# A change to a kernel

A Trainium2 kernel in Tile. Each change is traced through the code before it is run; then its result is given, and at the end why.

## The inputs

From the reference program:

~~~python
D_MODEL = 1024
BATCH = 1
SEQ = 512
DEPTH = 1
DEC_BATCH = 8
DEC_SEQ = 8
PAST_LEN = 4096
PAGE_SIZE = 128
P_DIM = 256
H_A = 4
DH_A = 64
E_A = 2 * DH_A
H_R = 4
K_R = 128
V_R = 128
HGRN_CHUNK = 32
Q_BLOCK = 128
N_GROUPS = 4
EXPERTS_PER_GROUP = 4
N_EXPERTS = N_GROUPS * EXPERTS_PER_GROUP
TOP_K = 2
D_EXPERT = 256
ROPE_THETA = 10000.0
EPS = 1e-6
NEG_INF = -1e30
ATT_WIDTH = H_A * E_A
REC_WIDTH = H_R * V_R
IN_WIDTHS = (2 * H_A * DH_A, 2 * H_A * DH_A, H_A * E_A, H_R * K_R, H_R * K_R, H_R * V_R, H_R * V_R, D_MODEL, D_MODEL)
D_IN = sum(IN_WIDTHS)
kernel_name = 'diffattn_hgrn2_hmoe_hybrid_step'
~~~

The reference program's inputs, by name, type and shape:

~~~text
x_prompt: float32 [1, 512, 1024]
x_sample: float32 [8, 8, 1024]
p_prompt: float32 [1, 1, 512, 256]
p_sample: float32 [1, 8, 8, 256]
cache_k: float32 [1, 320, 128, 4, 2, 64]
cache_v: float32 [1, 320, 128, 4, 128]
state_hgrn: float32 [1, 8, 4, 128, 128]
page_table: int32 [8, 32]
g_mix: float32 [1, 1024]
w_in: float32 [1, 1024, 5632]
lam: float32 [1, 4, 64]
g_subln: float32 [1, 128]
lb_param: float32 [2, 512]
g_rec: float32 [1, 128]
w_branch_a: float32 [1, 512, 1024]
w_branch_r: float32 [1, 512, 1024]
w_out: float32 [1, 1024, 1024]
g_ffn: float32 [1, 1024]
w_route_group: float32 [1, 1024, 4]
b_route_group: float32 [1, 4]
w_route_expert: float32 [1, 1024, 16]
b_route_expert: float32 [1, 16]
w_exp_gate: float32 [1, 16, 1024, 256]
w_exp_up: float32 [1, 16, 1024, 256]
w_exp_down: float32 [1, 16, 256, 1024]
g_ple: float32 [1, 1024]
w_ple_gate: float32 [1, 1024, 1024]
w_ple: float32 [1, 256, 1024]
g_final: float32 [1024]
~~~

## The kernel

This version passes the check below. Parts that the changes do not touch are left out, as marked.

~~~python
from collections import defaultdict
from contextlib import ExitStack
import numpy as np
import concourse.bass as bass
import concourse.tile as tile
from concourse import mybir
F32 = mybir.dt.float32
F32R = mybir.dt.float32r
BF = mybir.dt.bfloat16
I32 = mybir.dt.int32
AF = mybir.ActivationFunctionType
ALU = mybir.AluOpType
AX = mybir.AxisListType
PSUM = bass.MemoryType.PSUM
D = 1024
SEQ = 512
NB = 8
T = 8
# ... lines 19 to 23 left out
H = 4
# ... lines 25 to 29 left out
NE = 16
# ... lines 31 to 86 left out
NV = 5
VW = 1
KA = 4
KG = 5
# ... lines 91 to 110 stand in the diff
    base = {"q": 0, "k": 512, "v": 1024, "qr": 1536, "fr": 2048, "ir": 2560, "gr": 3072, "ga": 3584, "gg": 4608}
    order = [("q", h) for h in range(4)]
    gates = [("ga", m) for m in range(8)] + [("gg", m) for m in reversed(range(8))]
    for x in ORDER:
        if isinstance(x, int):
            order, gates = order + gates[:x], gates[x:]
        else:
            order += [("k", x[1]), ("v", x[1])] if x[0] == "kv" else [(w, x[1]) for w in ("fr", "qr", "ir", "gr")]
# ... lines 119 to 131 left out
def wkey(tl):
    return ("e", tl) if tl < NE else ("f", tl - NE)
def _horder():
    r = []
    for tl in range(NE + 2):
        k, b = wkey(tl), wkey(tl - 1)
        now = [(*k, q) for q in range(4)] if tl <= NE else []
        then = [(*b, q) for q in (4, 5)] if tl else []
        r += now[:2] + then[:1] + now[2:] + then[1:]
    return r + [("pg", k) for k in range(8)]
HORDER = _horder()
class Event:
    def __init__(self):
        self.t = None
class Lane:
    def __init__(self, gen, prio, t=0.0):
        self.gen, self.prio, self.t, self.wait, self.done, self.eng = gen, prio, t, None, Event(), None
def _free(ap):
    return int(np.prod(ap.shape[1:]))
class Engine:
    def __init__(self, k, eng, cost):
        self.k, self.eng, self.cost, self.clk, self.last = k, eng, cost, 0.0, None
    def __getattr__(self, name):
        f = getattr(self.eng, name)
        def g(*a, **kw):
            lane = self.k.lane
            if "dma" in name:
                out = kw.get("out", a[0] if a else None)
# ... lines 160 to 162 left out
            else:
                hop = 0.0 if lane.eng is None else (0.0 if self is self.k.pe else 0.06) if lane.eng is self else HOP
# ... lines 165 to 197 left out
class Kern:
    def __init__(self, tc, a, o):
# ... lines 200 to 203 left out
        nc.raw = r
# ... lines 205 to 210 left out
        self.lanes, self.lane = [], None
        self.cap, self.used, self.bufs = {}, {}, {}
        self.sure, self.held = {"qkv": 2, "attn": 5, "hgrn": 3}, 0
    def spawn(self, gen, prio):
        l = Lane(gen, prio, self.lane.t if self.lane else 0.0)
        self.lanes.append(l)
        return l.done
    def run_lanes(self, until=None):
        while self.lanes if until is None else any(e.t is None for e in until):
            ok = [l for l in self.lanes if self.can(l)]
            if not ok:
                raise RuntimeError(f"lanes stuck: {[(l.gen.__name__, l.wait) for l in self.lanes]} {self.used}")
            now = [l for l in ok if l.t <= self.pe.clk]
            if now:
                l = min(now, key=lambda x: x.prio)
            else:
                l = min(ok, key=lambda x: x.t)
                self.pe.clk = l.t
            self.lane = l
            try:
                w = next(l.gen)
                l.wait = w
            except StopIteration:
                l.done.t = l.t
                self.lanes.remove(l)
            self.lane = None
    def can(self, l):
        w = l.wait
        if w is None:
            return True
        if isinstance(w, Event):
            if w.t is None:
# ... lines 243 to 245 left out
            return True
        if callable(w):
            return w() is not None
        return self.used[w[0]] + (w[1]() if callable(w[1]) else w[1]) <= self.cap[w[0]]
# ... lines 250 to 258 stand in the diff
        ev.t = self.lane.t
    def free(self, tag, n=1):
        self.used[tag] -= n
        assert self.used[tag] >= 0
    def take(self, tag):
        self.used[tag] += 1
        assert self.used[tag] <= self.cap[tag], tag
    def pool(self, st, name, tags, **kw):
        p = st.enter_context(self.tc.tile_pool(name=name, bufs=1, **kw))
        for k, v in tags.items():
            self.cap[k], self.used[k], self.bufs[k] = v, 0, v
            self.pools[k] = p
    def tl(self, tag, shape, dt=F32):
        self.n += 1
        self.take(tag)
        return self.pools[tag].tile(list(shape), dt, name=f"{tag}_{self.n}", tag=tag, bufs=self.bufs[tag])
    def f(self, dt=F32, w=NT):
        return self.tl("F", [128, w], dt)
    def t(self, pool, shape, dt=F32, tag=None):
        self.n += 1
        return pool.tile(list(shape), dt, name=f"{tag}_{self.n}", tag=tag)
    def small(self, shape, dt=F32, tag="sm"):
        self.n += 1
        w = int(np.prod(shape[1:]))
        return (self.pQ if w > 32 else self.pS).tile(list(shape), dt, name=f"{tag}_{self.n}", tag=f"{tag}{w}", bufs=8 if tag == "sm" and w <= 16 else 4 if tag == "oh" else 1 if tag in ("al", "w", "wx", "d") else 2)
    def cb(self, k):
        o, n = COFF[k]
        return (self.constc if k in CC else self.constb)[:, o:o + n]
    def aside(self, f):
        t, eng = self.lane.t, self.lane.eng
        f()
        e, self.lane.t, self.lane.eng = self.lane.t + HOP2, t, eng
        return e
    def split(self, hi, lo, src):
        self.nc.scalar.copy(hi, src)
        self.nc.vector.tensor_tensor(lo, src, hi.bitcast(F32), op=ALU.subtract)
    def rstd(self, ss, n, shape):
# ... lines 296 to 298 left out
        x, ti, y, tm = (self.pS.tile(list(shape), d, name=f"{t}_{self.n}", tag=f"{t}{w}", bufs=4)
# ... lines 300 to 306 left out
        for _ in range(3):
# ... lines 308 to 335 left out
    def setup_rest(self):
# ... lines 337 to 371 left out
        hg = self.t(self.pK, [128, 1], F32, "hgrec")
# ... lines 373 to 375 left out
    def lane_start(self):
# ... lines 377 to 379 left out
        ones = self.t(self.pK, [128, 128], F32, "ones")
        nc.raw.vector.memset(ones, 1.0)
        nc.raw.scalar.activation(self.small([128, 1]), ones[:, 0:1], AF.Exp)
        self.ones = ones
        self.xh, self.xl = [], []
        xr, ar = [], []
# ... lines 386 to 394 left out
        self.constb = self.t(self.pK, [128, ncb], F32, "constb")
# ... lines 396 to 458 left out
    def issue_w(self, j):
        i, c = j // 2, slice(j % 2 * 512, j % 2 * 512 + 512)
        raw = self.tl("raw", [128, 512])
# ... lines 462 to 475 left out
    def lane_wsplit(self):
        for i in range(60):
            yield self.wrev[2 * i]
            kind, j = CHUNKS[i]
            if kind != "out" or j not in HYS:
                yield ("hi", 1)
                yield ("lo", 1)
                hi, lo = self.tl("hi", [128, 1024], F32R), self.tl("lo", [128, 1024], F32R)
            else:
                yield self.midev
                yield ("Hy", 2)
                hi, lo = self.tl("Hy", [128, 1024], F32R), self.tl("Hy", [128, 1024], F32R)
# ... lines 488 to 494 left out
    def in_proj(self, i):
# ... lines 496 to 499 left out
        hi, lo = (x.rearrange("p (k c) -> p k c", k=8) for x in self.wsp[c])
        z, late = None, []
        gate = IN_ORDER[i][0] in ("gg", "ga")
        for n in range(2):
            yield ("in", 1)
            ps = self.tl("in", [128, 512])
# ... lines 506 to 640 left out
    def lane_attn(self):
# ... lines 642 to 648 left out
        for h in range(4):
            yield self.hev[h]
            for qb in range(4):
# ... lines 652 to 661 left out
                for c in range(2):
                    s = s2[c]
                    nc.vector.tensor_tensor(s[:, n - 128:n], s[:, n - 128:n], self.cb("causal"), op=ALU.add)
                    mx = self.small([128, 1])
# ... lines 666 to 787 left out
    def lane_values(self):
        nc = self.nc
        acc = self.tl("acc", [128, 4, 128])
# ... lines 791 to 822 left out
    def finish_batch(self, b):
        nc = self.nc
        ob = self.ob[b]
        on = self.small([128, 128])
        bm = self.small([64, 128])
        sm, sl = self.sm[b % 3], self.sl[b % 3]
        xm, xt = self.xm, self.small([128, 32])
# ... lines 830 to 890 left out
        self.at = [self.t(self.pR, [128, 128], F32, f"at{i}") for i in range(2)]
# ... lines 892 to 896 left out
    def split_y(self, b, h):
        yield ("H", 1)
        hl = self.tl("H", [128, 2, NT], F32R)
        y = self.y[b, h]
        if b:
            self.split(hl[:, 0], hl[:, 1], y)
        else:
            self.split(hl[:, 0, :SEQ], hl[:, 1, :SEQ], y[:, :SEQ])
            self.split(hl[:, 0, SEQ:], hl[:, 1, SEQ:], self.yas[:, h])
        self.free("F")
        self.ysp[b, h] = hl
        self.set(self.yev[b, h])
    def branches(self):
# ... lines 910 to 913 left out
        for b in (1, 0):
            for m in range(8):
                i = CH_AT["br", (1 - b) * 4 + m // 2]
                yield self.wev[2 * i + 1]
                hi, lo = (x.rearrange("p (m k c) -> p m k c", m=2, k=4)[:, m % 2] for x in self.wsp[i])
                yield self.gev[b, m]
                g, gr = self.gt[b, m], self.gt[1, m]
                for n in range(2):
                    tag = "in" if self.midev.t is None else ("in", "in", "sc")[bank % 3]
                    bank += 1
                    yield (tag, 1)
                    ps = self.tl(tag, [128, 512])
                    for k in range(4):
                        yield self.yev[b, k]
                        yh, yl = self.ysp[b, k][:, 0], self.ysp[b, k][:, 1]
                        nc.tensor.matmul(ps[:, :HALF], hi[:, k], yh[:, sl[n]], start=k == 0, stop=False)
                        nc.tensor.matmul(ps[:, :HALF], hi[:, k], yl[:, sl[n]], start=False, stop=False)
                        nc.tensor.matmul(ps[:, :HALF], lo[:, k], yh[:, sl[n]], start=False, stop=k == 3)
                    self.aside(lambda: nc.vector.scalar_tensor_tensor(g[:, sl[n]], g[:, sl[n]], 1.0, ps[:, :HALF], op0=ALU.add, op1=ALU.mult))
                    self.free(tag)
                if m % 2:
                    self.free("hi")
                    self.free("lo")
                if b == 0:
# ... lines 938 to 944 stand in the diff
                    self.free("F", 2)
                    self.mg.append((h, l))
                    self.mgev[m].t = e
                self.set(self.brev[8 * (1 - b) + m])
            self.free("H", 4)
    def rows_setup(self):
        nc, a = self.nc, self.a
        W = self.tt
# ... lines 953 to 962 left out
        nc.vector.tensor_copy(cbf[:, 1], self.ones)
# ... lines 964 to 972 left out
    def grow_load(self, i, tag):
        g = self.tl(tag, [128, D])
        e = self.aside(lambda: (self.nc.gpsimd if i else self.nc.sync).dma_start(g, self.a["grows"][i:i + 1, :].to_broadcast([128, D])))
        self.grow[i] = g
        return e
    def lane_route(self, i):
        nc = self.nc
        t0, n = TOK[i]
        for j in range(2):
# ... lines 982 to 985 left out
            xs = x1[:n, j * 512:j * 512 + 512]
            hT = self.f(w=512)
            self.aside(lambda: nc.scalar.activation(hT[:n], xs, AF.Square, accum_out=self.ssq[:n, i, j:j + 1]))
            yield ("F", 1)
# ... lines 990 to 996 stand in the diff
            yield ("aux", 1)
            p = self.tl("aux", (128, 4, 128))
            for k in range(4):
                nc.tensor.transpose(p[:, k, :n], xs[:, k * 128:k * 128 + 128], self.cb("ident")[:n, :n])
            nc.scalar.copy(hT.rearrange("p (k t) -> p k t", k=4)[:, :, :n], p[:, :, :n])
            self.free("aux")
            if j:
                def rstd():
                    ss = self.ssq[:n, i, 0:1]
                    nc.vector.tensor_tensor(ss, ss, self.ssq[:n, i, 1:2], op=ALU.add)
                    self.rr[i] = yield from self.rstd(ss, D, [n, 1])
                er = self.spawn(rstd(), self.lane.prio)
# ... lines 1009 to 1021 left out
        self.set(self.lgev[i])
# ... lines 1023 to 1028 left out
        if self.routed == 5:
            for c, n, i in ((0, 128, 4), (512, 64, 1)):
                nc.gpsimd.dma_start(self.hf_d[c:c + i * n, D:].rearrange("(i p) c -> p i c", i=i), self.rc[:n, c // 128:c // 128 + i])
            self.free("H")
    def lane_mdma(self):
        yield self.plev
        for i, key in enumerate(HORDER):
            if i < NMR + 2:
                yield self.wrev[min(119, MPACE[0] + int(i * MPACE[1]))]
            if key == ("f", 0, 0):
                yield self.ovev
                self.expert(0)
            if key == ("e", 8, 0):
                yield self.pwev
                yield ("H", 1)
                self.plt = self.tl("H", [128, 2, NT])
                self.hres = 0
# ... lines 1046 to 1065 stand in the diff
            self.set(self.xgev[tl])
            self.lane.t -= 1.5
    def lane_further(self, j):
        self.expert(j)
        for q in range(6):
            yield from self.mload(("f", j, q))
    def run(self):
        tc, nc = self.tc, self.nc
        EV = lambda n: [Event() for _ in range(n)]
        self.pools = {}
        self.go, self.kvgo, self.rbev, self.qev, self.newev, self.slev, self.slev2, self.ovev, self.kvend = EV(9)
        self.xev, self.wrev, self.wev, self.zev, self.kev, self.vev = EV(8), EV(120), EV(120), EV(44), EV(128), EV(128)
        self.xev1, self.hev, self.accev, self.finev, self.ptev = EV(10), EV(4), EV(NB), EV(NB), EV(4 * NB)
        self.cbev, self.midev, self.setev, self.inev, self.gatego, self.outev, self.plev, self.gapev, self.pwev, self.growev = EV(10)
# ... lines 1080 to 1086 stand in the diff
        self.gsev, self.gev, self.gt = EV(44), {(b, m): Event() for b in range(2) for m in range(8)}, {}
        self.yev, self.ysp = {(b, h): Event() for b in range(2) for h in range(4)}, {}
        self.grow, self.x1, self.routed, self.rr = {}, [], 0, {}
        self.mrev, self.mwev = defaultdict(Event), defaultdict(Event)
        self.mraw, self.mw, self.xg, self.xs, self.hid, self.pw = {}, {}, {}, {}, {}, {}
        self.xgev, self.xsev, self.hidev = EV(NTL), EV(NTL), EV(NTL)
        tiles = list(range(NE + 1))
        with ExitStack() as ctx:
            self.ctx = ctx
            ctx.enter_context(tc.manual_schedule())
            one = lambda st, name, **k: st.enter_context(tc.tile_pool(name=name, bufs=1, **k))
            self.pK, self.pS = one(ctx, "pK"), one(ctx, "pS")
            dram = one(ctx, "dr", space=bass.MemoryType.DRAM)
            self.hf_d = dram.tile([NT, D + 2], F32, name="hf_d")
            self.g_d = dram.tile([44, 128, NT], F32, name="g_d")
            self.y_d = dram.tile([NTL * 128, D], F32, name="y_d")
            self.pool(ctx, "pH", {"H": 8}, side="right")
            self.c1 = ExitStack()
            self.pool(ctx, "psA", {"in": 2, "sc": 2, "acc": 1, "aux": 3}, space=PSUM)
            self.ca, ck = ExitStack(), ExitStack()
            self.pJ = one(self.ca, "pJ")
            self.pool(self.ca, "pA", {**CAPS, "raw": 3, "hi": 2, "lo": 2})
            self.pR, self.pQ = one(ck, "pR"), one(ck, "pQ")
            self.pool(ck, "pKV", {"K": NK, "V": NV, "P": 1, "pt": 2, "ob": 2, "raw2": 3, "S": 5})
            mid, gap, alls = [self.inev], [], []
            lanes = [(self.lane_start(), 0), (self.lane_wdma(), 0), (self.lane_kv(), 0), (self.lane_setup(), 0),
# ... lines 1113 to 1117 left out
            for k, (g, w) in enumerate(lanes):
                e = self.spawn(g, k)
                alls.append(e)
                if w:
                    (None, mid, gap)[w].append(e)
# ... lines 1123 to 1136 stand in the diff
    def lane_pv(self):
        nc = self.nc
        for h in range(4):
            ss = self.small([128, 4], F32, "pss")
            for qb in range(4):
# ... lines 1142 to 1153 left out
                self.used["p0"] -= 1
                nc.scalar.copy(pts[:, :n], pt[:, :qb + 1].rearrange("p k t -> p (k t)"))
# ... lines 1156 to 1161 left out
                def end():
                    scr = self.small([128, 128])
                    nc.scalar.copy(y[:, qb * 128:qb * 128 + 128], po)
# ... lines 1165 to 1174 left out
            r = yield from self.rstd(ss, E, [128, 4])
# ... lines 1176 to 1350 left out
    def lane_dispatch(self):
        nc, W = self.nc, self.tt
        V = nc.vector
        for e in self.lgev:
# ... lines 1355 to 1358 left out
        def argmax(v, oh, tag):
            m, eq, ix = W(tag, 5), W("eq", 5, 4), W("ix", 5)
            V.reduce_max(m, v, axis=AX.X)
            V.tensor_tensor(eq, v, bc(m[:, :, None], 5, 4), op=ALU.is_ge)
            V.scalar_tensor_tensor(eq, eq, -64.0, bc(self.io64[:, None, :], 5, 4), op0=ALU.mult, op1=ALU.add)
            V.tensor_reduce(ix, eq, axis=AX.X, op=ALU.min)
# ... lines 1365 to 1371 left out
        V.reduce_sum(ls, tmp, axis=AX.X)
# ... lines 1373 to 1384 left out
        V.tensor_tensor(mb, oh[:, 0], oh[:, 1], op=ALU.add)
        yield
        yield ("aux", 2)
        pr = self.tl("aux", (128, 5, 16))
# ... lines 1389 to 1394 stand in the diff
        V.reduce_sum(r, R.rearrange("p c i e -> p (c i) e"), axis=AX.X)
        yield
        s4, q, rr, q0 = W("s4", 10, 4), W("q", 10), W("rr", 10), W("q0", 10)
        V.tensor_tensor(s4, bc(self.thr[:, None, :], 10, 4), bc(r[:, :, None], 10, 4), op=ALU.is_le)
        V.reduce_sum(q, s4, axis=AX.X)
# ... lines 1400 to 1413 left out
                nc.tensor.matmul(pi, am[:, j], rhs[:, j].rearrange("p a e -> p (a e)"), start=j == 0, stop=j == 9)
        self.slots = self.t(self.pK, [128, NTL], I32, "slots")
        lo = W("lo", 16)
        V.tensor_copy(lo, pi[:, 0:16])
# ... lines 1418 to 1423 stand in the diff
            nc.tensor.matmul(pn, self.ones_b, mb[:, i], start=i == 0, stop=i == 4)
        cnt, nov, inc, ovb, z16 = (W(t, 16) for t in ("cnt", "nov", "inc", "ovb", "z16"))
        V.memset(z16, 1.0)
# ... lines 1427 to 1432 left out
        V.tensor_tensor(ovb, inc, nov, op=ALU.subtract)
# ... lines 1434 to 1442 left out
        V.reduce_sum(ef, ge, axis=AX.X)
# ... lines 1444 to 1446 left out
        self.set(self.ovev)
# ... lines 1448 to 1450 left out
        V.reduce_sum(ob, R.rearrange("p c i e -> p (c i) e"), axis=AX.X)
# ... lines 1452 to 1466 left out
        self.set(self.slev2)
        yield
        V.tensor_tensor(R.rearrange("p c i e -> p (c i) e"), ohf, bc(io16[:, None, :], 10, 16), op=ALU.mult)
        V.reduce_sum(ex, R.rearrange("p c i e -> p (c i) e"), axis=AX.X)
        V.scalar_tensor_tensor(x, ex, 16.0, o, op0=ALU.subtract, op1=ALU.subtract)
# ... lines 1472 to 1479 left out
        V.tensor_tensor(eg, lg[:, :, 0:4], bc(gm[:, :, None], 5, 4), op=ALU.subtract)
        V.tensor_tensor(d, v2, v1, op=ALU.subtract)
# ... lines 1482 to 1485 left out
        V.reduce_sum(se, eg, axis=AX.X)
        V.scalar_tensor_tensor(se, d, 1.0, se, op0=ALU.add, op1=ALU.mult)
        V.reciprocal(wt[:, :, 0], se)
        V.tensor_tensor(wt[:, :, 1], wt[:, :, 0], d, op=ALU.mult)
        self.wt = wt
        yield self.pwev
# ... lines 1492 to 1501 stand in the diff
        q = key[-1]
        src = a["w_pg" if pg else "w_gu" if q < 4 else "w_dn"]
        if pg:
            src = src[q]
        elif key[0] == "e":
            src = src[key[1], q % 4]
        else:
            src = src[bass.ds(self.fe[key[1]], 1), q % 4].rearrange("o p n -> (o p) n")
# ... lines 1510 to 1529 stand in the diff
            for c in range(2):
                nc.gpsimd.indirect_dma_start(out=y[c][:n], out_offset=None, in_=self.y_d,
# ... lines 1532 to 1538 stand in the diff
            for c in range(2):
                nc.vector.scalar_tensor_tensor(x[:n, s], ys[i][c][:n, s], self.wt[:n, i, c:c + 1], x[:n, s], op0=ALU.mult, op1=ALU.add)
            nc.scalar.activation(ys[i][1][:n, s], x[:n, s], AF.Square, accum_out=ss[i][:, h:h + 1])
        def turn(i, h):
            n = TOK[i][1]
            if h == 0:
                xs[i] = self.tl("xs", [128, 2, 8, 128], F32R)
# ... lines 1546 to 1549 left out
            nc.scalar.copy(xs[i][:, 0, 4 * h:4 * h + 4, :n], p[:, :, :n])
            return p
        def low(i, h, p):
            n, g = TOK[i][1], slice(4 * h, 4 * h + 4)
            nc.vector.tensor_tensor(xs[i][:, 1, g, :n], p[:, :, :n], xs[i][:, 0, g, :n].bitcast(F32), op=ALU.subtract)
            self.free("sc")
        def mul(i, j, k0, k1):
            n = TOK[i][1]
            if k0 == 0:
                ps[i, j] = self.tl("in", [128, 512])
            for k in range(k0, k1):
                wh, wl = (w[:, j * 512:j * 512 + 512] for w in self.mw["pg", k])
                for a, w, s, e in ((0, wh, k == 0, False), (0, wl, False, False), (1, wh, False, k == 7)):
                    nc.tensor.matmul(ps[i, j][:n], xs[i][:, a, k, :n], w, start=s, stop=e)
            if (j, k1) == (1, 8):
                self.free("xs")
        def factor(i):
# ... lines 1567 to 1569 left out
            r = yield from self.rstd(ss[i][:, 0:1], D, [n, 1])
            yield
            nc.vector.tensor_scalar(ss[i][:, 1:2], r, 0.5, None, op0=ALU.mult)
        def gate(i, j):
            n = TOK[i][1]
            nc.scalar.activation(ys[i][0][:n, half(j)], ps[i, j][:n], AF.Tanh, scale=ss[i][:, 1:2])
# ... lines 1576 to 1581 left out
        def last(i):
# ... lines 1583 to 1585 left out
            r2[i] = yield from self.rstd(ss[i][:, 2:3], D, [n, 1])
        def store(i):
            t0, n = TOK[i]
            th = ys[i][0]
            nc.vector.scalar_tensor_tensor(th[:n], self.x1[i][:n], r2[i], self.grow[1][:n], op0=ALU.mult, op1=ALU.mult)
            nc.sync.dma_start(self.o["y"][t0:t0 + n, :], th[:n])
        def mixed(gens, rest):
            gens, rest = list(gens), list(rest)
            while gens or rest:
                for g in list(gens):
# ... lines 1596 to 1599 left out
                if rest:
                    rest.pop(0)()
# ... lines 1602 to 1634 left out
    def further(self):
        nc, tc = self.nc, self.tc
        keep = self.lanes, dict(self.used)
        self.lanes, self.inner = [], True
        nov = nc.raw.values_load(self.ovx[0:1, MAXOV:MAXOV + 1], min_val=0, max_val=MAXOV)
        with ExitStack() as si:
            for j in range(1, MAXOV):
                si.enter_context(tc.If(nov > j))
                self.spawn(self.lane_further(j), 0)
                self.spawn(self.lane_mx([NE + j]), 1)
# ... lines 1645 to 1651 stand in the diff
            self.nc.vector.tensor_tensor(
                q[:, :, a].rearrange("p x (t c) -> p x t c", c=2),
                self.qrep.rearrange("p h d n -> p (h d) n")[:, :, b * T:b * T + T, None].to_broadcast([128, 8, T, 2]),
                self.cb("camask")[:, None, None, 2 * a:2 * a + 2].to_broadcast([128, 8, T, 2]), op=ALU.mult)
    def lane_zero(self):
# ... lines 1657 to 1661 left out
        nc.sync.dma_start(self.y_d[(NE + 1) * 128:, :].rearrange("(p j) (a n) -> p (j a) n", a=2, p=128),
                          z[:, None, :].to_broadcast([128, 2 * MAXOV - 2, 512]))
        self.free("G")
    def lane_x1(self):
        nc = self.nc
        yield self.yev[0, 3]
        for i, (t0, n) in enumerate(TOK):
            yield ("H", 1)
            x1 = self.tl("H", [128, D])
            self.x1ev[i].t = self.aside(lambda: nc.sync.dma_start(x1[:n], self.a["xtok"][t0:t0 + n, :]))
            self.x1.append(x1)
        yield ("H", 1)
        self.grow_load(0, "H")
        self.set(self.growev)
    def out_add(self, i, j, ps):
        n = TOK[i][1]
        xs = self.x1[i][:n, j * 512:j * 512 + 512]
        self.xev1[2 * i + j].t = self.aside(lambda: self.nc.vector.tensor_tensor(xs, xs, ps[:n], op=ALU.add))
    def out_mul(self, i, j, k, ps):
# ... lines 1681 to 1683 left out
        for m, w, st, sp in ((mh, wh, k == 0, False), (mh, wl, False, False), (ml, wh, False, k == 7)):
            self.nc.tensor.matmul(ps[:n], m[:, t0:t0 + n], w, start=st, stop=sp)
    def lane_out(self):
        yield self.midev
        tags = ("acc", "sc", "aux", "aux", "aux")
        ps = []
        for t in tags:
            yield (t, 1)
            ps.append(self.tl(t, [128, 512]))
        for c in range(4):
# ... lines 1694 to 1696 left out
            for i in range(5):
                for k in (2 * c, 2 * c + 1):
                    self.out_mul(i, 0, k, ps[i])
                if c == 3:
                    yield self.x1ev[i]
                    self.out_add(i, 0, ps[i])
                    self.free(tags[i])
                yield
            self.free("hi")
            self.free("lo")
        self.set(self.outev)
    def out_second(self):
# ... lines 1709 to 1716 left out
        ps = {}
# ... lines 1718 to 1720 left out
        for c in range(4, 4 + NE2):
            yield self.wev[2 * CH_AT["out", c] + 1]
            for i in range(5):
                if c == 4:
                    yield from bank(i)
                for k in (2 * c - 8, 2 * c - 7):
                    self.out_mul(i, 1, k, ps[i])
                yield
            drop(c)
        for i in range(5):
            if NE2 == 0:
                yield from bank(i)
            for c in range(4 + NE2, 8):
                yield self.wev[2 * CH_AT["out", c] + 1] if i == 0 else None
                for k in (2 * c - 8, 2 * c - 7):
                    self.out_mul(i, 1, k, ps[i])
            self.out_add(i, 1, ps[i])
# ... lines 1738 to 1741 left out
    def lane_ple(self):
        nc, a = self.nc, self.a
        yield self.midev
        raw = self.plw = [self.tl("mr", [128, D]) for _ in range(2)]
        rp = [self.tt(f"rp{k}", NT) for k in range(2)]
        for k in range(2):
            nc.sync.dma_start(raw[k], a["w_pl"][:, k])
            nc.sync.dma_start(rp[k], a["pT"][:, k])
        self.set(self.plev)
        yield self.xev1[PEV]
        for i in range(NPE):
            yield from self.ple_mul(i, raw, rp, "mr")
            self.mres -= 1
        self.set(self.pwev)
    def ple_mul(self, i, raw, rp, tag):
        nc, (t0, n) = self.nc, TOK[i]
        b = ("in", "sc")[i % 2]
        ps = []
        for j in range(2):
            yield (b, 1)
            p = self.tl(b, [128, 512])
            for k in range(2):
                yield
                nc.tensor.matmul(p[:n], rp[k][:, t0:t0 + n], raw[k][:, j * 512:j * 512 + 512], start=k == 0, stop=k == 1)
            ps.append(p)
        yield (tag, 1)
        o = self.pw[i] = self.tl(tag, [128, D])
        for j, p in enumerate(ps):
            self.aside(lambda: nc.scalar.copy(o[:n, j * 512:j * 512 + 512], p[:n]))
            self.free(b)
    def lane_yr(self):
        yield self.inev
        for h in range(4):
            yield self.yrev[h]
            yield from self.split_y(1, h)
    def lane_gap(self, waits):
# ... lines 1778 to 1821 stand in the diff
        def mt(t, g):
            if t >= nt:
                return
            tl = tiles[t]
            if g == 0:
                yield self.xgev[tl]
                yield ("xs", 1)
                xs[t] = self.tl("xs", [128, 2, 8, 128], F32R)
            yield ("sc", 1)
            p = self.tl("sc", (128, 4, 128))
            for k in range(4):
                c0 = (4 * g + k) * 128
# ... lines 1834 to 1843 stand in the diff
                yield ("in", 1)
                ps[t] = self.tl("in", [128, 512])
            w = yield from need(key)
            for k in range(2):
                wh, wl = (x[:, k * 512:k * 512 + 512] for x in w)
                x = xs[t][:, :, 2 * q + k]
                nc.tensor.matmul(ps[t], x[:, 0], wh, start=q + k == 0, stop=False)
                nc.tensor.matmul(ps[t], x[:, 0], wl, start=False, stop=False)
                nc.tensor.matmul(ps[t], x[:, 1], wh, start=False, stop=q + k == 4)
            drop(key)
# ... lines 1854 to 1859 stand in the diff
                nc.scalar.activation(h[:, 0], ps[t][:, :DE], AF.Tanh, scale=xr[t][:, 0:1])
                nc.vector.scalar_tensor_tensor(h[:, 0], h[:, 0], 1.0, ps[t][:, :DE], op0=ALU.add, op1=ALU.mult)
                nc.vector.scalar_tensor_tensor(h[:, 1], h[:, 0], xr[t][:, 1:2], ps[t][:, DE:], op0=ALU.mult, op1=ALU.mult)
            self.aside(f)
            self.free("in")
        def turn(t):
# ... lines 1866 to 1869 left out
            for k in range(2):
                nc.tensor.transpose(p[:, k], hid[t][:, 1, k * 128:k * 128 + 128], self.cb("ident"))
            yield ("hs", 1)
            h = hs[t] = self.tl("hs", [128, 2, 2, 128], F32R)
            self.aside(lambda: self.split(h[:, 0], h[:, 1], p))
            self.free("sc")
            self.free("hd")
        def dn(t, c):
            if t < 0:
                return
            tl = tiles[t]
# ... lines 1881 to 1889 stand in the diff
            p = self.tl(tag, [128, 512])
            for k in range(2):
                wh, wl = (x[:, k * 512:k * 512 + 512] for x in w)
                nc.tensor.matmul(p, hs[t][:, 0, k], wh, start=k == 0, stop=False)
                nc.tensor.matmul(p, hs[t][:, 0, k], wl, start=False, stop=False)
                nc.tensor.matmul(p, hs[t][:, 1, k], wh, start=False, stop=k == 1)
            drop(key)
            self.aside(lambda: nc.scalar.copy(y[t][:, c * 512:c * 512 + 512], p))
            self.free(tag)
# ... lines 1899 to 1905 stand in the diff
        for g in range(2):
            yield from mt(0, g)
        for t in range(nt):
            for o in STEP:
                yield from ops[o](t)
                yield
        yield from turn(nt - 1)
        for c in range(2):
            yield from sp()
            yield from dn(nt - 1, c)
        if not self.inner:
            while todo:
                yield from self.wsplit(todo.pop(0))
    def expert(self, j):
        self.fe[j] = self.nc.raw.values_load(self.ovx[0:1, j:j + 1], engines=[mybir.EngineType.SP], min_val=0, max_val=NE - 1)
def host(inputs):
# ... lines 1922 to 1925 left out
    xt = np.concatenate([x["x_prompt"].reshape(SEQ, D), x["x_sample"].reshape(NB * T, D)], 0)
    r["xtok"] = f(xt)
    r["xT"] = part(xt.T)
# ... lines 1929 to 1932 left out
    kc = x["cache_k"][0].reshape(-1, 64, 2, H, 2, 2, 32)
# ... lines 1934 to 1942 left out
    wr = np.concatenate([x["w_route_group"][0], x["w_route_expert"][0], np.zeros((D, 12), np.float32)], 1)
# ... lines 1944 to 1949 left out
    r["w_gu"] = f(gu.reshape(NE, 4, 2, 128, 512).transpose(0, 1, 3, 2, 4).reshape(NE, 4, 128, 1024))
    r["w_dn"] = f(x["w_exp_down"][0].reshape(NE, 2, 128, 2, 512).transpose(0, 3, 2, 1, 4).reshape(NE, 2, 128, 1024))
    r["w_pg"] = f(x["w_ple_gate"][0].reshape(8, 128, D))
# ... lines 1953 to 1956 left out
    r["constb"] = f(np.concatenate([CONST[k] for k in CB], 1))
    return r
OUTS = {"y": (NT, D), "k": (NT, 512), "v": (NT, 512), "sp": (128, 4, 128), "ss": (128, 4, NB, 128)}
# ... lines 1960 to 1977 left out
~~~

## The check

Each version is built for the chip and then run in the instruction-level simulator with its race detector on. The run must end, and the outputs must be finite and agree with the reference within bounds. A version can fail by a data race, a semaphore race, a deadlock, NaN or inf, wrong values, a read of memory that it has not written, or a refusal by the build. The simulator fills memory that was never written with NaN and refuses most reads of bytes that still belong to an earlier tile. Tile gives a tile its slot at its first write; tiles of one tag take their slots in the order in which the code first writes them, while other ready work may be reordered; a deadlock over slots is found when the kernel is built.

## Change 1, to the kernel above

~~~diff
--- before.py
+++ after.py
@@ -91,20 +91,18 @@
 NMR = 15
 NHY = 2
 NE2 = 1
-PT = ("X", "Xo", "mro")
+PT = ("mr", "mr", "H")
 NPE = 2
 PEV = 9
-NMW = 10
+NMW = 12
 NY = 3
-YT = "Yo",
 MPACE = 98, 1
 HYS = 4, 7
-NMX = 0
-NX = 2
+NX = 3
+NWARM = 3, 4
 SWITCH = 0.0
 HOP, HOP2, DLAT = 0.2, 0.2, 2.0
 PA, PB = 0.066, 2050
-PLO = []
 STEP = "satsbxsmcssdsnhy"
 NG = 5
 def _in_cols():
@@ -250,9 +248,9 @@
     def pick(self, *tags, n=1):
         def f():
             for t in tags:
-                if (t[-1] == "o" if self.inner else t[-1] != "o" or self.fev.t is not None):
-                    if self.used.get(t, 0) + n <= self.cap.get(t, 0) - (0 if self.gapev.t is None else self.mres if t == "mr" else self.hres if t == "H" else 0):
-                        return t
+                r = 0 if self.gapev.t is None else self.mres if t == "mr" else self.hres if t == "H" else 0
+                if self.used.get(t, 0) + n <= self.cap.get(t, 0) - r:
+                    return t
             return None
         return f
     def set(self, ev):
@@ -938,7 +936,7 @@
                     yield ("F", 2)
                     h, l = self.f(F32R), self.f(F32R)
                     def merge():
-                        nc.gpsimd.tensor_tensor(g, g, gr, op=ALU.add)
+                        nc.vector.tensor_tensor(g, g, gr, op=ALU.add)
                         nc.scalar.activation(h, g, AF.Copy, scale=0.5)
                         nc.vector.scalar_tensor_tensor(l, g, 0.5, h.bitcast(F32), op0=ALU.mult, op1=ALU.subtract)
                     e = self.aside(merge)
@@ -990,7 +988,7 @@
             yield self.growev
             hg = self.f(w=512)
             def store():
-                nc.gpsimd.tensor_tensor(hg[:n], xs, self.grow[0][:n, j * 512:j * 512 + 512], op=ALU.mult)
+                nc.vector.tensor_tensor(hg[:n], xs, self.grow[0][:n, j * 512:j * 512 + 512], op=ALU.mult)
                 nc.gpsimd.dma_start(self.hf_d[t0:t0 + n, j * 512:j * 512 + 512], hg[:n])
             self.aside(store)
             self.free("F")
@@ -1046,20 +1044,28 @@
                 self.aside(lambda: self.nc.sync.dma_start(self.plt, self.a["pT"]))
             yield from self.mload(key)
     def lane_msplit(self, keys):
+        nc = self.nc
         yield self.gapev
         for key in keys:
-            yield from self.wsplit(key, True)
+            yield from self.wtake(key)
+            self.aside(lambda: nc.scalar.copy(self.mw[key][0], self.mraw[key][0]))
+        yield self.slev
+        for key in keys:
+            hi, lo = self.mw[key]
+            raw, tag = self.mraw[key]
+            self.aside(lambda: nc.vector.tensor_tensor(lo, raw, hi.bitcast(F32), op=ALU.subtract))
+            self.free(tag)
+            self.set(self.mwev[key])
+            yield
     def lane_mx(self, tiles):
         nc = self.nc
         yield self.gapev
         yield self.slev
         for tl in tiles:
-            if tl == NE:
+            if tl >= NE:
                 yield self.slev2
-            w = self.pick("X", "Xo")
-            yield w
-            tag = self.xt[tl] = w()
-            x = self.tl(tag, [128, D + 2])
+            yield ("X", 1)
+            x = self.tl("X", [128, D + 2])
             nc.gpsimd.indirect_dma_start(out=x, out_offset=None, in_=self.hf_d,
                                          in_offset=bass.IndirectOffsetOnAxis(ap=self.slots[:, tl:tl + 1], axis=0))
             self.xg[tl] = x
@@ -1080,7 +1086,7 @@
         self.mgev, self.brev, self.x1ev, self.yrev = EV(8), EV(16), EV(5), EV(4)
         self.fe = {}
         self.dispev, self.mres, self.hres, self.nbank = Event(), NPE, 1, 0
-        self.lgev, self.fev, self.inner, self.mwt, self.xt = EV(5), Event(), False, {}, {}
+        self.lgev, self.x0ev, self.inner, self.mwt = EV(5), Event(), False, {}
         self.qbd = {}
         self.pev, self.pc, self.hpev, self.hp, self.y = EV(16), [], EV(4), {}, {}
         self.wraw, self.wsp, self.z, self.ks, self.vs_ = [], [], {}, [], []
@@ -1123,14 +1129,13 @@
             alls.append(self.spawn(self.lane_mid(mid, ck), 8))
             alls.append(self.spawn(self.lane_gap(gap), 8))
             self.spawn(self.lane_mdma(), 0)
-            self.spawn(self.lane_msplit(HORDER[:NG]), 10)
+            self.spawn(self.lane_msplit(HORDER[:NG]), 1)
             self.spawn(self.lane_mx(tiles), 1)
-            self.run_lanes(alls + self.xgev[:1])
+            moe = self.spawn(self.lane_moe(tiles, HORDER[NG:]), 1)
+            self.spawn(self.lane_rest(moe), 0)
+            self.run_lanes()
             self.further()
-            for l in self.lanes:
-                l.prio = min(l.prio, 1)
-            moe = self.spawn(self.lane_moe(tiles, HORDER), 1)
-            self.spawn(self.lane_tail(moe), 0)
+            self.spawn(self.lane_tail(), 0)
             self.run_lanes()
     def more(self, n, who=None):
         return ("F", lambda: n + sum(v for k, v in self.sure.items() if k != who))
@@ -1389,6 +1394,7 @@
         nc.tensor.matmul(pr.rearrange("p i e -> p (i e)"), self.upper_b, mb.rearrange("p i e -> p (i e)"), start=True, stop=False, skip_group_check=True)
         for j in range(4):
             nc.tensor.matmul(pr[:, j + 1:], self.ones_b, bc(mb[:, j:j + 1], 4 - j, 16), start=False, stop=j == 3, skip_group_check=True)
+        self.warm(NWARM[0])
         R, r = W("R", 2, 5, 16), W("r", 10)
         V.tensor_tensor(R, oh, bc(pr[:, None], 2, 5, 16), op=ALU.mult)
         self.free("aux")
@@ -1418,6 +1424,8 @@
         V.scalar_tensor_tensor(self.slots[:, 0:16], pi[:, 16:32], 128.0, lo, op0=ALU.mult, op1=ALU.add)
         self.free("aux")
         self.set(self.slev)
+        self.warm(NWARM[1])
+        yield self.x0ev
         yield ("aux", 1)
         pn = self.tl("aux", (128, 16))
         for i in range(5):
@@ -1492,10 +1500,17 @@
         self.c1.close()
         self.pool(self.ctx, "pN", {"hd": 2, "hs": 2, "Yo": NY}, side="right")
         self.set(self.dispev)
+    def warm(self, n):
+        def f():
+            p = self.tl("acc", [128, 512])
+            for _ in range(n):
+                self.nc.tensor.matmul(p, self.ones, self.constb[:, :512], start=True, stop=True)
+            self.free("acc")
+        self.aside(f)
     def mload(self, key):
         a = self.a
         pg = key[0] == "pg"
-        w = self.pick(*(("mr", "mro") if pg else ("H", "mr", "mx", "mro") if self.gapev.t is not None else ("mr", "H")))
+        w = self.pick(*(("mr",) if pg else ("mro",) if self.inner else ("H", "mr", "mro") if self.gapev.t is not None else ("mr", "H")))
         yield w
         tag = w()
         raw = self.tl(tag, [128, 1024])
@@ -1510,20 +1525,17 @@
         t = self.aside(lambda: self.nc.sync.dma_start(raw, src))
         self.mraw[key] = raw, tag
         self.mrev[key].t = t
-    def lane_tail(self, moe):
-        nc = self.nc
-        yield self.mwev["f", 0, 5]
-        yield self.mrev["pg", 0]
+    def lane_rest(self, moe):
         yield moe
         yield self.mwev["pg", 7]
         for i, t in zip(range(NPE, 5), PT):
             yield from self.ple_mul(i, self.plw, [self.plt[:, k] for k in range(2)], t)
         self.free("mr", 2)
-        k = min(10, NMR - 2 - max(0, 14 - NMW - NMX))
-        yield ("mr", k)
-        yield ("mro", 1)
-        yield ("X", 10 - k)
-        rt = ["mr"] * k + ["X"] * (10 - k)
+    def lane_tail(self):
+        nc = self.nc
+        room = {t: self.cap[t] - self.used[t] for t in ("mr", "mro", "X", "mw")}
+        rt = [t for t in room for _ in range(room[t])][:10]
+        yield None
         ys, ss, xs, ps, r2 = [], [], {}, {}, {}
         for i, (t0, n) in enumerate(TOK):
             y = [self.tl(t, [128, D]) for t in rt[2 * i:2 * i + 2]]
@@ -1532,7 +1544,7 @@
                                              in_offset=bass.IndirectOffsetOnAxis(ap=self.rows[:n, c * 5 + i:c * 5 + i + 1], axis=0))
             ys.append(y)
             ss.append(self.small([128, 4], F32, f"s4{i}_")[:n])
-        self.grow_load(1, "mro")
+        self.grow_load(1, "H")
         half = lambda h: slice(h * 512, h * 512 + 512)
         def add(i, h):
             n, x, s = TOK[i][1], self.x1[i], half(h)
@@ -1645,7 +1657,7 @@
                 self.spawn(self.lane_moe([NE + j], [("f", j, q) for q in (0, 1, 2, 3, 4, 5)]), 2)
                 self.run_lanes()
         assert self.used == keep[1]
-        self.lanes, self.inner, self.fev.t = keep[0], False, 0.0
+        self.lanes, self.inner = keep[0], False
     def query(self, b):
         q = self.qbd[b] = self.t(self.pQ, [128, 8, 2, 16], F32, f"qbd{b % 2}")
         for a in range(2):
@@ -1778,44 +1790,44 @@
         for w in waits:
             yield w
         self.ca.close()
-        self.pool(self.ctx, "pXg", {"X": NX, "Xo": 1, "mro": 2})
-        self.pool(self.ctx, "pM", {"mw": NMW, "mwo": 2, "mx": NMX, "xs": 2})
+        self.pool(self.ctx, "pXg", {"X": NX, "mro": 2})
+        self.pool(self.ctx, "pM", {"mw": NMW, "xs": 2})
         self.set(self.gapev)
-    def wsplit(self, key, pool=False):
-        nc = self.nc
+    def wtake(self, key):
         yield self.mrev[key]
-        pg = key[0] == "pg"
-        w = self.pick("mw", "mwo", *(("mx", "mr") if pg else ()), n=2)
+        w = self.wroom(key)
         yield w
         tag = self.mwt[key] = w()
-        hi, lo = self.mw[key] = [self.tl(tag, [128, 1024], F32R) for _ in range(2)]
+        self.mw[key] = [self.tl(tag, [128, 1024], F32R) for _ in range(2)]
+    def wroom(self, key):
+        return self.pick("Yo" if self.inner else "mw", *(("mr",) if key[0] == "pg" else ()), n=2)
+    def wsplit(self, key):
+        nc = self.nc
+        yield from self.wtake(key)
+        hi, lo = self.mw[key]
         raw, tag = self.mraw[key]
         def split():
-            if pg:
+            if key[0] == "pg":
                 g = self.smalls[:, SM["g_ple"][0] + key[1]:][:, 0:1]
                 nc.scalar.activation(hi, raw, AF.Copy, scale=g)
                 nc.vector.scalar_tensor_tensor(lo, raw, g, hi.bitcast(F32), op0=ALU.mult, op1=ALU.subtract)
             else:
-                nc.scalar.copy(hi, raw)
-                (nc.gpsimd if pool else nc.vector).tensor_tensor(lo, raw, hi.bitcast(F32), op=ALU.subtract)
-        if self.dispev.t is None:
-            split()
-        else:
-            self.aside(split)
+                self.split(hi, lo, raw)
+        self.aside(split)
         self.free(tag)
         self.set(self.mwev[key])
     def lane_moe(self, tiles, keys):
         nc = self.nc
         nt = len(tiles)
-        todo = [k for k in keys if k not in self.mw]
-        xs, xr, ps, hid, hs, y, yt, count = {}, {}, {}, {}, {}, {}, {}, [0]
+        todo = list(keys)
+        xs, xr, ps, hid, hs, y = {}, {}, {}, {}, {}, {}
         def sp():
-            if todo and self.mrev[todo[0]].t is not None and self.pick("mw", "mwo", *(("mx", "mr") if todo[0][0] == "pg" else ()), n=2)() is not None:
-                count[0] += 1
-                yield from self.wsplit(todo.pop(0), count[0] % 6 in PLO)
+            if todo and self.mrev[todo[0]].t is not None and self.wroom(todo[0])() is not None:
+                yield from self.wsplit(todo.pop(0))
         def need(key):
             while key in todo:
                 yield from self.wsplit(todo.pop(0))
+            yield self.mwev[key]
             return self.mw[key]
         def drop(key):
             self.free(self.mwt[key], 2)
@@ -1834,10 +1846,12 @@
                 nc.tensor.transpose(p[:, k], self.xg[tl][:, c0:c0 + 128], self.cb("ident"))
             self.aside(lambda: self.split(xs[t][:, 0, 4 * g:4 * g + 4], xs[t][:, 1, 4 * g:4 * g + 4], p))
             self.free("sc")
+            if t == 0 and g and not self.inner:
+                self.set(self.x0ev)
             if g:
                 xr[t] = self.small([128, 2], F32, "xr")
                 self.aside(lambda: nc.gpsimd.tensor_copy(xr[t], self.xg[tl][:, D:]))
-                self.free(self.xt[tl])
+                self.free("X")
         def gu(t, q):
             key = (*wkey(tiles[t]), q)
             if q == 0:
@@ -1854,6 +1868,7 @@
             if q == 3:
                 self.free("xs")
         def act(t):
+            yield self.dispev
             yield ("hd", 1)
             h = hid[t] = self.tl("hd", [128, 2, DE])
             def f():
@@ -1881,9 +1896,8 @@
             key = (*wkey(tl), 4 + c)
             w = yield from need(key)
             if c == 0:
-                yt[t] = "Yo" if self.inner else YT[t % len(YT)]
-                yield (yt[t], 1)
-                y[t] = self.tl(yt[t], [128, D])
+                yield ("Yo", 1)
+                y[t] = self.tl("Yo", [128, D])
             self.nbank += 1
             tag = "aux" if self.nbank % 4 else "acc"
             yield (tag, 1)
@@ -1899,7 +1913,7 @@
             if c:
                 self.free("hs")
                 self.aside(lambda: nc.sync.dma_start(self.y_d[tl * 128:tl * 128 + 128, :], y[t]))
-                self.free(yt.pop(t))
+                self.free("Yo")
         ops = {"a": lambda t: gu(t, 0), "b": lambda t: gu(t, 1), "c": lambda t: gu(t, 2), "d": lambda t: gu(t, 3),
                "x": lambda t: mt(t + 1, 0), "y": lambda t: mt(t + 1, 1), "h": act, "t": lambda t: turn(t - 1),
                "m": lambda t: dn(t - 1, 0), "n": lambda t: dn(t - 1, 1), "s": lambda t: sp()}
~~~

### Trace

**Step 1. Hunks in order.**
- Constants: `NMW` 10→12, `NX` 2→3, `NWARM` added; `YT`, `NMX`, `PLO` removed; `PT` now `("mr","mr","H")`.
- `pick`: the "o" rule and `fev` go.
- `merge` and `store`: one gpsimd `tensor_tensor` each moves to vector.
- `lane_msplit`: takes five `mw` pairs, writes each `hi` by scalar, and writes each `lo` by vector after `slev`.
- `lane_mx`: one tag, `X`.
- `run`: `lane_moe` and `lane_rest` start before dispatch ends; `further` follows them, then `lane_tail`.
- `lane_dispatch`: two `warm` calls on PSUM `acc`, and a wait on `x0ev`.
- `mload`: inner raws use `mro`.
- `lane_tail`: takes rooms from `mr, mro, X, mw`; `grows[1]` goes to `H`.
- `lane_gap`: pools `X` 3, `mro` 2, `mw` 12, `xs` 2.
- `wtake`, `wroom`, `wsplit`, `need`, `act`, `dn`: new waits, with `Yo` as the inner weight tag.

**Step 2. Space.** Before: `X` 2 + `Xo` 1, `mro` 2, `mw` 10 + `mwo` 2, `mx` 0. After: `X` 3, `mro` 2, `mw` 12. The slot count is the same, 3 + 2 + 12. `Yo` keeps `NY` = 3. No growth.

**Step 3. Engine moves.** `nc.vector.tensor_tensor(g, g, gr, op=ALU.add)` and the `hg` multiply read and write SBUF fp32 tiles, legal on VectorE. Each still writes its output ahead of its readers in the code: scalar copy and `l` for `g`, the gpsimd DMA for `hg`. Tile draws those edges.

**Step 4. Do the early `hi` writes upset slot order in `mw`?** `wtake` makes hi0, lo0, … hi4, lo4: 10 of 12. First writes are hi0..hi4, then lo0..lo4. `lane_moe` begins with `yield self.xgev[tl]`, behind `slev`, so its first split, `("e",1,1)`, comes near the `lo` writes and raises the count to 12. A thirteenth tile needs `drop(("e",0,0))`, which `gu` calls after that key's matmuls; these follow the `lo` write because `need` ends with `yield self.mwev[key]`. The count never passes 12, and every release stands on earlier instructions.

**Step 5. Order of keys.** `HORDER` starts e0:0–3, e1:0,1, e0:4, e1:2,3, e0:5. `STEP` at t=0 uses e0:0..3; at t=1 it uses a=e1:0, b=e1:1, m=e0:4, c=e1:2, d=e1:3, n=e0:5. Consumption follows the split order, so when `need` still has to split its key, every older pair has been dropped and there is room. At t=16, `tiles` holds NE, `wkey` gives ("f",0), and `ovev` releases its loads.

**Step 6. Is there a cycle between dispatch and moe?** Dispatch sets `slev`, calls `warm`, then waits for `x0ev`. That is set in `mt(0,1)`, which needs `xgev[0]` (`slev`, `gapev`, gather) and `sc`, nothing later in dispatch. Then dispatch goes on to `ovev`, `slev2`, `pwev` and `dispev`; `act(0)` waits for `dispev`. `hd`, `hs` and `Yo` exist only from the `pN` line, just before `dispev` is set; all their users follow `act`. The members of `gap` are left out; the old `if self.dispev.t is None` shows splits behind `gapev` ran before dispatch ended.

**Step 7. Can `pwev` be starved while moe holds `in`?** `ple_mul(0)` holds two `in` banks, and `in` has 2. If `gu(0,0)` took one first, `act(0)` would wait for `dispev`, hence for `pwev`, hence for that bank. `lane_ple` starts at `xev1[9]`, the last output add, whereas `gu(0,0)` lies behind routing, `slev` and a gather. So `ple_mul(0)` takes its banks far earlier. It may then wait for one `mr`; after `gapev`, `pick` keeps `mres` = 2 back, and `lane_msplit` frees its raws after `slev`, without needing moe. `ple_mul(1)` takes two `sc`, which `mt` holds only briefly. The cycle does not form on the expected lane order, though no line states that order.

**Step 8. `warm`.** `self.tl("acc", ...)` asserts one free `acc`. `lane_out` frees its `acc` at c=3, before routing can finish; `dn` cannot run before `dispev`. At both calls `acc` is free as far as the printed users go. The operands are `ones` [128,128] F32, written by `memset`, and `constb[:, :512]`; the output is 512 fp32, one bank. That result is never read. The width `ncb` is left out.

**Step 9. `further` with `Yo` for weights.** The cap is 3. A key 0–3 pair uses 2 and is dropped before the next. Key 4: pair 2 + `y` 1 = 3; after the drop, 1; key 5 again makes 3; all are freed at c=1. `y` is first written by the copy of c=0, ahead of the key 5 split. `sp` sees room only for n=2, so it cannot overfill. `mro` has 2 for six raws freed by each split, and `X` needs 1 of 3. `assert self.used == keep[1]` balances. `act` finds `dispev` set, and `x0ev` is skipped by `not self.inner`.

**Step 10. Tail capacity.** Eight `pg` pairs are 16 tiles over `mw` and `mr`; `plw` 2 and `pw` 2 sit in `mr`. With six pairs in `mw` and two in `mr`, `mr` holds 8; `PT` adds 2 for 10 of 15, then `free("mr", 2)`. Left: 15+2+3+12 = 32, less 16 and 4, is 12, at least the 10 that `rt` takes. Five pairs in `mr` would jam `PT` (14 + 2 > 15), but `pick` prefers `mw`, where by then only the last two tiles' pairs compete, so two or three in `mr` is the likely range.

**Step 11. `H` at the end.** Five `x1`, `plt`, `pw[4]` and `grow[1]` make 8 of 8; `grow[0]` was freed when `routed == 5`. `X` slots are D+2 wide, so a [128, D] tile fits.

**Step 12. Small reads.** `xr` has two buffers; `y` writes xr[t+1] after `h` queues act(t)'s reads, and xr[t+2] comes after act(t+1). `free("X")` follows the read of `xg[tl][:, D:]`. The gather of `hf_d` is a tracked DRAM tile access. No stale read appears.

**Step 13. Weighing.** No printed line yields a race or an unwritten read. The riskiest new access is moe running before dispatch ends; `yield self.dispev` in `act` closes it for `hd`, `hs` and `Yo`, and `yield self.mwev[key]` closes it for the late `lo`. What remains is a stuck lane or an assertion at build (steps 7, 8, 10), none of which follows from the printed counts. The forecast is a pass.

Verdict before the run: it passes the check (chance of passing: 72 in 100).

### Result

The version passed the check.

## Why change 1 passed

A near version deadlocked:

~~~text
DeadlockException: Deadlock detected!
Tile H_1992_11494 (needed by I-11483, BassTileConditionalBlock from kernel.py::1652) is waiting for a slot of tag 'H' of pool 'pH' (bufs=8); only 5 of that tag's slots are held (by H_1262_8424, H_1263_8426, H_1264_8428, H_1265_8430, H_1331_8826), but this control-flow block can't start until as many are free as its body uses.
If the tiles on a line above must be live at the same time, raise bufs= for their tag or give some of them another tag.
  line 1988, in kernel: with tile.TileContext(nc) as tc:
~~~

From that version to this one:

~~~diff
--- before.py
+++ after.py
@@ -92,5 +92,5 @@
 NHY = 2
 NE2 = 1
-PT = ("mr", "mr", "mr")
+PT = ("mr", "mr", "H")
 NPE = 2
 PEV = 9
@@ -1511,5 +1511,5 @@
         a = self.a
         pg = key[0] == "pg"
-        w = self.pick(*(("mr", "mro") if pg else ("H", "mr", "mro") if self.gapev.t is not None else ("mr", "H")))
+        w = self.pick(*(("mr",) if pg else ("mro",) if self.inner else ("H", "mr", "mro") if self.gapev.t is not None else ("mr", "H")))
         yield w
         tag = w()
~~~

The easiest place to break was the conditional body in `further`. By the message's rule, such a block starts only when as many slots of a tag are free as its body uses.

In the near version, `mload` after `gapev` offered `("H", "mr", "mro")` inside the block too, so raws with key `("f", j, q)` could land in `H`. Its error names the block waiting for an `H` tile with 5 of 8 slots held, likely the five `x1` tiles, which live until `store`. Those holders do not go away before the block, so the wait never ends. How many `H` slots the body asked for is not printed.

`("mro",) if self.inner` keeps those raws out of `H`. `mro` is drained by then: `run_lanes()` runs every earlier lane to its end before `further()`, each `wsplit` frees its raw, and `pg` loads may now use only `("mr",)`, so none enters `mro`. Of the other body tags, `X` and `Yo` are drained by then as well: `mt` frees each earlier `X` tile and `dn` each earlier `Yo` tile. The changed `PT` moves one outer tile to `H` and is not in the message.

On a chip. No chip run of this version is shown, and a pass in the simulator leaves that open.

The trace in hindsight. The forecast was right. Step 9 decided it: it put the inner raws in `mro`, with 2 slots, and counted `Yo` and `X`. It tested these against lane counts alone, without the rule that a block needs its slots free before it starts, so the real risk was only half closed. Step 6 rested on the left-out members of `gap`, step 8 on the left-out `ncb`, and step 10 on an unprinted `mr` capacity, assumed to be `NMR` = 15, and a guess of two or three pairs in `mr`. The pass settles the doubts of steps 7, 8 and 10 for this build: no lane stuck and no assertion raised.

To carry over. When a change lets code inside a conditional block take tiles, check for each tag that the slots held across the block leave as many free as the body uses, beyond the kernel's own counters.
